# A change to a kernel

A Trainium2 kernel in raw Bass. Each change is traced through the code before it is run; then its result is given, and at the end why.

## The inputs

From the reference program:

~~~python
D_MODEL = 1024
BATCH = 1
SEQ = 256
DEPTH = 2
GRID_W = 64
CTX_LEN = 256
EPS = 1e-6
N_HEADS = 8
HEAD_DIM = 64
V_DIM = 2 * HEAD_DIM
QK_W = N_HEADS * 2 * HEAD_DIM
ATTN_W = N_HEADS * V_DIM
ROPE_HALF = HEAD_DIM // 2
ROPE_BASE = 10000.0
Q_BLOCK = 128
POOL_SIZES = (2, 4, 8, 16)
N_POOL_GROUPS = 4
POOL_W = D_MODEL
POOL_G = POOL_W // N_POOL_GROUPS
CONV_W = D_MODEL
CONV_K = 3
N_BRANCH = 3
N_MOD = 6
N_KEYS = 128
N_EXPERTS = N_KEYS * N_KEYS
PEER_HEADS = 8
PEER_TOPK = 16
PEER_QDIM = 256
PEER_HALF = PEER_QDIM // 2
PEER_CHUNK = 128
Q_OFF = 0
K_OFF = Q_OFF + QK_W
V_OFF = K_OFF + QK_W
POOL_OFF = V_OFF + ATTN_W
CIN_OFF = POOL_OFF + POOL_W
CB_OFF = CIN_OFF + CONV_W
CC_OFF = CB_OFF + CONV_W
GATE_OFF = CC_OFF + CONV_W
IN_W = GATE_OFF + N_BRANCH * D_MODEL
PLE_DIM = 256
MIX_WIDTH = D_MODEL
RET_HEAD_DIM = 128
RET_HEADS = (MIX_WIDTH // 2) // RET_HEAD_DIM
RET_WIDTH = RET_HEADS * RET_HEAD_DIM
MOBA_HEAD_DIM = 128
MOBA_WIDTH = MOBA_HEADS * MOBA_HEAD_DIM
def setup_inputs(seed=0):
    out = dict(first_inputs(seed))
    for name, value in second_inputs(seed + 1).items():
        if name != "x":
            out[name + "_2"] = value
    return out
def setup_inputs(seed=0):
    import zlib
    import numpy as np
    out = dict(_drawn_inputs(seed))
    spreads = {}
    factors = {'q_norm_g': 5.734,
     'k_norm_g': 5.631,
     'lam_vecs': 2.861,
     'attn_norm_g': 4.069,
     'pool_scale': 3.441,
     'norm_g_2': 2.954,
     'ret_norm_g_2': 6.261,
     'q_norm_g_2': 8.0,
     'k_norm_g_2': 8.0,
     'ple_norm_g_2': 15.82}
    for name, (base, spread) in spreads.items():
        noise = np.random.default_rng([zlib.crc32(name.encode()), seed]).standard_normal(out[name].shape)
        drawn = base * np.exp(spread * noise) if base else spread * noise
        out[name] = __import__('jax').numpy.asarray(drawn.astype(out[name].dtype))
    for name, factor in factors.items():
        out[name] = (out[name] * factor).astype(out[name].dtype)
    return out
~~~

## The kernel

This version passes the check below. Parts that the changes do not touch are left out, as marked.

~~~python
import itertools
import math
from contextlib import ExitStack
import numpy as np
import concourse.bass as bass
from concourse import mybir
F32 = mybir.dt.float32
U32 = mybir.dt.uint32
ALU = mybir.AluOpType
ACT = mybir.ActivationFunctionType
AX_X = mybir.AxisListType.X
P = 128
BANK = 512
D = 1024
KC = D // P
SEQ = 256
NT = 2
N_HEADS, HEAD_DIM = 8, 64
GRID_W = 64
EPS = 1e-6
POOL_SIZES = (2, 4, 8, 16)
K_OFF, V_OFF, POOL_OFF, CIN_OFF, GATE_OFF = 1024, 2048, 3072, 4096, 7168
N_EXPERTS, N_KEYS = 16384, 128
PEER_HEADS, TOPK = 8, 16
# ... lines 25 to 34 stand in the diff
N_BUCKETS, MAX_DISTANCE = 32, 2048
ROOT = math.sqrt(2.0 / math.pi)
class Counts:
# ... lines 38 to 42 left out
    def at(self, key):
# ... lines 44 to 47 left out
    def inc(self, ins, *key):
        self.n += self.step
        ins.then_inc(self.sem, self.step)
        if key:
            self.counts.put(key, self.n)
        return self.n
class Lane:
# ... lines 55 to 58 left out
    def beside(self):
        return Lane(self.name, self.e, self.ops, self.passed)
    def inc(self, ins, *key):
        self.last = self.ops.inc(ins, *key)
    def until(self, signal, value):
        if self.passed.get(signal, 0) < value:
            self.e.wait_ge(signal.sem, value)
            self.passed[signal] = value
    def wait_ge(self, of, *key):
        signal = of.ops if isinstance(of, Lane) else of
        self.until(signal, signal.counts.at(key))
# ... lines 70 to 74 left out
    def mark(self, *key):
        self.ops.counts.put(key, max(self.ops.n, 1))
def alone(program):
    for _ in program:
        pass
def together(main, sides):
    def items():
        for first, last, program in sides:
            for share in program:
                yield first + (last - first) * share
    side = items()
    due = next(side, None)
    for slot in main:
        while due is not None and due <= slot:
            due = next(side, None)
    while due is not None:
        due = next(side, None)
class Kernel:
    def __init__(self, nc, ctx, counts, dram):
        self.nc, self.d, self.counts = nc, dram, counts
        def signal(name, step):
            return Signal(ctx.enter_context(nc.semaphore(name)), counts, step)
# ... lines 97 to 100 left out
        self.sp = Lane("sp", nc.sync, signal("sp_ops", 1))
# ... lines 102 to 111 left out
        self.band_in = signal("band_landed", 16)
        self.keys_in = signal("keys_landed", 16)
        self.first_q_in = signal("first_query_weights_landed", 16)
        self.ahead_in = signal("ahead_landed", 16)
        self.tables_in = signal("tables_landed", 16)
        self.p_in = signal("p_landed", 16)
        self.stored = signal("stored", 16)
        self.mods_out = [signal(f"mods_stored{g}", 16) for g in range(3)]
# ... lines 120 to 126 stand in the diff
        self.slots = {call: {row: slot for row, (slot, _) in zip(self.peer_order(), plan)} for call, plan in self.plan_of.items()}
        def sb(name, *shape, dt=F32):
            return ctx.enter_context(nc.sbuf_tensor(name, [P, *shape], dt))
        self.h = sb("h", 4, D)
        self.xT = sb("xT", KC, BANK)
        self.w = [sb(f"w{s}", KC * BANK) for s in range(2)]
        self.big = sb("big", 4, 4 * D)
        self.merged = sb("merged", 4, D)
        self.bb = sb("bb", 16 * 256)
        self.bc = sb("bc", 6, D)
# ... lines 137 to 139 left out
        self.ident = sb("ident", P)
        self.rope = sb("rope", 2, 4, 32)
        self.small = sb("small", 640)
# ... lines 143 to 145 left out
        self.ps = ctx.enter_context(nc.psum_tensor("ps", [P, 8, BANK], F32))
# ... lines 147 to 149 left out
        self.mcol = self.small[:, 320:384]
# ... lines 151 to 156 left out
    def after(self, lane, stage):
        for e in self.engines:
            lane.wait_ge(e, "end", stage, e.name)
# ... lines 160 to 168 left out
    def load_row(self, sp, i, row, *key, dst=None):
        n = row.shape[-1]
        dst = self.bc[:, i, 0:n] if dst is None else dst
        self.row_in[i].inc(sp.e.dma_start(dst, row.broadcast_to((P, n))), "row", *key)
    def linear_load(self, sp, name, c, source, kc=KC, last=0):
        self.load_w(sp, c % 2, [(self.wk(c % 2, kc), source(c))], (name, "mm", c, last), name, c)
    def linear_sp(self, sp, name, chunks, source, kc=KC, last=0):
# ... lines 176 to 193 left out
    def transposed_pe(self, pe, name, src, n_tiles, banks=8, ready=None):
        for tile in range(n_tiles):
            if ready:
                ready(tile)
            for half in range(2):
                i = 2 * tile + half
                if i >= banks:
                    pe.wait_ge(self.act, name, "turned", i - banks)
# ... lines 202 to 205 left out
    def transposed_act(self, act, name, n_tiles, dst, banks=8):
# ... lines 207 to 216 left out
    def norm_act(self, act, name, tiles):
        junk = self.tmp[:, 0:2, :].rearrange("p a b -> p (a b)")
        for i, tile in enumerate(tiles):
            act.inc(act.x.activation(junk, self.h[:, tile, :], ACT.Square, accum_out=self.small[:, 8 + i:9 + i]))
        act.mark(name, "squares")
    def norm_pool(self, pool, name, n, col=8):
        s = self.small[:, col:col + n]
        pool.wait_ge(self.dve, name, "mean")
        pool.inc(pool.e.tensor_tensor(s, s, self.minus_half.broadcast_to((P, n)), ALU.pow), name, "rstd")
    def norm_dve(self, dve, name, tiles, dst, slots, modulated):
        n = len(tiles)
        gain = None
        if slots is not None:
            gain, shift = self.bc[:, slots[0], :], self.bc[:, slots[2], :]
            dve.wait_ge(self.row_in[slots[0]], "row", name, 0)
        if modulated:
            dve.wait_ge(self.row_in[slots[1]], "row", name, 1)
            dve.wait_ge(self.row_in[slots[2]], "row", name, 2)
            dve.inc(dve.x.scalar_tensor_tensor(out=gain, in0=self.bc[:, slots[1], :], scalar=1.0, in1=gain, op0=ALU.add, op1=ALU.mult))
        s = self.small[:, 8:8 + n]
        dve.wait_ge(self.act, name, "squares")
        dve.inc(dve.x.tensor_scalar(s, s, 1.0 / D, EPS, ALU.mult, ALU.add), name, "mean")
        dve.wait_ge(self.pool, name, "rstd")
        for i, tile in enumerate(tiles):
            rstd = self.small[:, 8 + i:9 + i]
# ... lines 242 to 252 left out
        for n, (row, dst) in enumerate(zip(rows, self.expert_rows())):
            self.load_row(sp, 3 + n, row, name, n, dst=dst)
    def expert_gain_dve(self, dve, name):
        gain, scale, _ = self.expert_rows()
        for i in range(3):
            dve.wait_ge(self.row_in[3 + i], "row", name, i)
        dve.inc(dve.x.scalar_tensor_tensor(out=gain, in0=scale, scalar=1.0, in1=gain, op0=ALU.add, op1=ALU.mult))
    def expert_norm_act(self, act, l, tile):
        act.wait_ge(self.dve, f"mix{l}", "added", tile)
        act.inc(act.x.activation(self.merged[:, tile, :], self.h[:, tile, :], ACT.Square, accum_out=self.small[:, 8 + tile:9 + tile]), f"norm2{l}0", "squares", tile)
    def expert_norm_pool(self, pool, name, tile):
        s = self.small[:, 8 + tile:9 + tile]
        pool.wait_ge(self.dve, name, "mean", tile)
        pool.inc(pool.e.tensor_tensor(s, s, self.minus_half, ALU.pow), name, "rstd", tile)
    def expert_norm_dve(self, dve, name, tile):
        s, out = self.small[:, 8 + tile:9 + tile], self.merged[:, tile, :]
        gain, _, shift = self.expert_rows()
        dve.wait_ge(self.act, name, "squares", tile)
        dve.inc(dve.x.tensor_scalar(s, s, 1.0 / D, EPS, ALU.mult, ALU.add), name, "mean", tile)
        dve.wait_ge(self.pool, name, "rstd", tile)
        dve.inc(dve.x.scalar_tensor_tensor(out=out, in0=self.h[:, tile, :], scalar=s, in1=gain, op0=ALU.mult, op1=ALU.mult))
        dve.inc(dve.x.tensor_tensor(out, out, shift, ALU.add), name, "normed", tile)
# ... lines 275 to 309 left out
        cT, slot, bank = self.small[:, 32:48], self.mod_slot[n], 6 + n % 2
# ... lines 311 to 327 left out
        ins = pe.e.matmul(self.ps[:, 6 + n % 2, P:P + 8], self.mrow[0:98, self.mod_place(n)], picked, start=True, stop=True)
        pe.inc(ins, "mod turned", n)
    def mod_out_act(self, act, n):
        l, c, at = n // 12, n % 12, self.mod_place(n)
# ... lines 332 to 346 left out
        first = 32 * (n // 12) + 8 * (n % 12)
        act.wait_ge(self.pe, "mod turned", n)
        act.inc(act.e.copy(self.mcol[:, first:first + 8], self.ps[:, 6 + n % 2, P:P + 8]), "mod column", n)
    def mod_columns_dve(self, dve, l):
        scale = self.mcol[:, 32 * l + 16:32 * l + 32].rearrange("p (k s) -> p k s", s=2)
        gain = self.small[:, 416 + 8 * l:424 + 8 * l].unsqueeze(2).broadcast_to((P, KC, 2))
        dve.wait_ge(self.bmod_in, "b_mod")
        dve.wait_ge(self.act, "mod column", 12 * l + 3)
        dve.inc(dve.x.scalar_tensor_tensor(out=scale, in0=scale, scalar=1.0, in1=gain, op0=ALU.add, op1=ALU.mult), "mod gain", l)
    def rstd_dve(self, dve, name, tiles, dst):
        n = len(tiles)
        s = self.small[:, 8:8 + n]
        dve.wait_ge(self.act, name, "squares")
        dve.inc(dve.x.tensor_scalar(s, s, 1.0 / D, EPS, ALU.mult, ALU.add), name, "mean")
        dve.wait_ge(self.pool, name, "rstd")
        for i, tile in enumerate(tiles):
            dve.inc(dve.x.tensor_scalar(dst(i), self.h[:, tile, :], self.small[:, 8 + i:9 + i], None, ALU.mult), name, "scaled", i)
# ... lines 364 to 395 left out
        dve.inc(dve.x.tensor_scalar(s, s, 1.0 / D, EPS, ALU.mult, ALU.add), name, "mean")
        dve.wait_ge(self.pool, name, "rstd")
        for tile in (2 * stream, 2 * stream + 1):
            dve.inc(dve.x.tensor_scalar(self.ba(tile), self.h[:, tile, :], self.small[:, 8 + tile:9 + tile], None, ALU.mult), name, "scaled", tile)
# ... lines 400 to 405 left out
                pe.wait_ge(self.dve, f"norm0{stream}", "scaled", tile)
# ... lines 407 to 426 left out
            pe.wait_ge(self.first_lane(k), f"norm0{tile // 2}", "modulated", k)
            return self.lhs(k, tile)
        return lhs
    def modulated_ready(self, pe, name):
        pe.wait_ge(self.act, name, "modulated", "act")
        pe.wait_ge(self.dve, name, "modulated", "dve")
# ... lines 433 to 497 left out
    def project_act(self, act, name, tiles, first, chunks, flip=0, beside=None):
# ... lines 499 to 558 left out
    def gated_sp(self, sp, l, branch, product, beside=None):
# ... lines 560 to 577 left out
    def gated_pe(self, pe, l, branch, tiles, product, beside=None):
# ... lines 579 to 613 left out
    def gated_act(self, act, l, branch, tiles, product, beside=None):
# ... lines 615 to 625 left out
    def gated_dve(self, dve, l, branch, tiles, product, first, scale_row=None, beside=None):
# ... lines 627 to 711 left out
        def scores(n):
            s, q = units[n % nu]
            pe.wait_ge(self.act, *key, "turned", n // nu, s, 1)
            if n >= 4:
                pe.wait_ge(self.act, *key, "o", n - 4)
            qkT = self.att_lane(s)
            for i in range(2):
                half = slice(64 * i, 64 * i + 64)
                ins = pe.e.matmul(self.ps[:, self.att_bank(n) + i, :], qkT[half, 0, q * P:(q + 1) * P], qkT[half, 1, :], start=True, stop=True)
            pe.inc(ins, *key, "scores", n)
# ... lines 722 to 752 left out
        scale = HEAD_DIM ** -0.5
# ... lines 754 to 792 left out
        bank = lambda n: 2 * ((n + 2) % 4)
        scale = HEAD_DIM ** -0.5
# ... lines 795 to 837 left out
            dve.inc(dve.x.tensor_scalar(ss, ss, 1.0 / P, EPS, ALU.mult, ALU.add), "att norm", l, tile, "mean")
            dve.wait_ge(self.pool, "att norm", l, tile, "rstd")
# ... lines 840 to 844 left out
            pool.wait_ge(self.dve, "att norm", l, tile, "mean")
            pool.inc(pool.e.tensor_tensor(ss, ss, self.minus_half.broadcast_to((P, 8)), ALU.pow), "att norm", l, tile, "rstd")
# ... lines 847 to 850 left out
        act.inc(act.x.activation(junk, self.h[:, tile, :], ACT.Square, accum_out=self.small[:, 8 + tile:9 + tile]), name, "squares", tile)
    def tile_mean_dve(self, dve, name, tile):
        s = self.small[:, 8 + tile:9 + tile]
        dve.wait_ge(self.act, name, "squares", tile)
        dve.inc(dve.x.tensor_scalar(s, s, 1.0 / D, EPS, ALU.mult, ALU.add), name, "mean", tile)
    def tile_rstd_pool(self, pool, name, tile):
        s = self.small[:, 8 + tile:9 + tile]
        pool.wait_ge(self.dve, name, "mean", tile)
        pool.inc(pool.e.tensor_tensor(s, s, self.minus_half, ALU.pow), name, "rstd", tile)
    def tile_normed_dve(self, dve, name, tile, gain=None):
        s, out, h = self.small[:, 8 + tile:9 + tile], self.merged[:, tile, :], self.h[:, tile, :]
        dve.wait_ge(self.pool, name, "rstd", tile)
# ... lines 863 to 866 left out
        dve.inc(ins, name, "normed", tile)
    def tile_turn_pe(self, pe, name, tile):
        for half in range(2):
# ... lines 870 to 872 left out
            pe.inc(ins, name, "turn", 2 * tile + half)
    def tile_turned_act(self, act, name, tile):
        for half in range(2):
            act.wait_ge(self.pe, name, "turn", 2 * tile + half)
            act.inc(act.e.copy(self.xT[:, 4 * half:4 * half + 4, tile * P:(tile + 1) * P],
                               self.ps[:, 4 + 2 * tile + half, :].rearrange("p (k t) -> p k t", k=4)), name, "turned", 2 * tile + half)
# ... lines 879 to 963 left out
        for half in range(2):
# ... lines 965 to 967 left out
            pe.inc(ins, f"mT{l}", "turn", 2 * tile + half)
# ... lines 969 to 971 left out
        pe.wait_ge(self.act, f"mT{l}", "turned", 2 * tile + 1)
# ... lines 973 to 984 left out
                pe.inc(ins, name, "gate", c, tile)
# ... lines 986 to 1033 left out
        for half in range(2):
            act.wait_ge(self.pe, f"mT{l}", "turn", 2 * tile + half)
            act.inc(act.e.copy(self.mixT()[:, 4 * half:4 * half + 4, tile * P:(tile + 1) * P],
                               self.ps[:, 4 + 2 * tile + half, :].rearrange("p (k t) -> p k t", k=4)), f"mT{l}", "turned", 2 * tile + half)
# ... lines 1038 to 1233 left out
    def layer1_dve(self, dve):
# ... lines 1235 to 1253 left out
        dve.wait_ge(self.row_in[3], "row", "pool scale", 1)
        for c in range(2):
            self.gate1_dve(dve, 2 + c)
            sg, scale = self.gate_rows(c), self.pool_scale1()[:, c * BANK:(c + 1) * BANK]
# ... lines 1258 to 1278 left out
    def aheadT(self):
        return self.merged[:, 0:2, :].rearrange("p a b -> p (a b)").rearrange("p (k t) -> p k t", k=KC)
    def ahead_w(self):
        return self.wk(0), self.w[1][:, 0:3 * D].rearrange("p (k g n) -> p k g n", k=KC, g=3)
    def ahead_prep_sp(self, sp):
        sp.wait_ge(self.pe, "peer00", "scores", STEPS - 1)
        rows = [self.d["norm2_g"][0:1, :], self.mod_row(0, 1, 3)(1), self.mod_row(0, 1, 3)(0)]
        for i, row in enumerate(rows):
            self.load_row(sp, 1 + i, row, "norm201", i, dst=self.bb[:, i * D:(i + 1) * D])
        sp.wait_ge(self.dve, "ctx", "conv", "all")
# ... lines 1289 to 1316 stand in the diff
    def ahead_sp(self, sp):
# ... lines 1318 to 1329 left out
    def ahead_gate_pe(self, pe):
        xT = self.aheadT()
# ... lines 1332 to 1359 left out
    def ahead_pe(self, pe):
        xT, place = self.aheadT(), self.ahead_place()
        proj_w, conv_w = self.ahead_w()
        for turn in range(KC):
            yield self.ahead_at(turn, 0)
            pe.wait_ge(self.w_in[0], "w", "ahead proj", turn)
            if turn:
                pe.wait_ge(self.dve, "ahead", "convolved", turn - 1)
            else:
                self.modulated_ready(pe, "norm10")
                pe.wait_ge(self.act, "peer01", "q out", 15)
            for i in range(2):
                for k in range(KC):
                    yield self.ahead_at(turn, (8 * i + k) / 40)
                    ins = pe.e.matmul(self.ps[:, 6 + i, :], xT[:, k, i * P:(i + 1) * P], proj_w[:, k, :], start=k == 0, stop=k == KC - 1)
                pe.inc(ins, "ahead", "proj", turn, i)
            pe.wait_ge(self.w_in[1], "w", "ahead conv", turn)
            for n, g in enumerate((2, 0, 1)):
                if n == 1:
                    pe.wait_ge(self.act, "ahead", "copied", turn)
                for k in range(KC):
                    if not k % 2:
                        yield self.ahead_at(turn, (16 + 6 * n + 0.75 * k) / 40)
                    ins = pe.e.matmul(place[g], conv_w[:, k, g, :], xT[:, k, :], start=k == 0, stop=k == KC - 1)
                pe.inc(ins, "ahead", "conv", turn, g)
        yield from self.ahead_gate_pe(pe)
# ... lines 1386 to 1427 left out
    def side_plan(self, name, stages, first, last):
        total = sum(time for _, time, _ in stages)
        plan, at, n = {"emptied": []}, first, 0
        for stage, time, by in stages:
# ... lines 1432 to 1434 left out
            at, n = at + length, n + len(by)
        self.plans[name] = plan
    def slot(self, name, stage, share, lag=0):
        at, length, _ = self.plans[name][stage]
# ... lines 1439 to 1653 left out
    def ctx_pe(self, pe):
        name, v = "ctx", self.ctx_views()
        lhs = lambda k, i: v["xT"][:, k, i * P:(i + 1) * P]
        yield self.slot(name, "q", 0)
        pe.wait_ge(self.act, "ctx xT")
        yield from self.side_linear_pe(pe, name, "q", 2, lhs)
        yield from self.ctx_att_pe(pe)
        yield from self.side_gated_pe(pe, name, "gate0", None, lhs, None)
        yield from self.side_conv_pe(pe, name, "conv", lambda k: v["xT"][:, k, :])
        yield from self.side_gated_pe(pe, name, "gate2", "conv", lhs, v["convT"], (self.dve, name, "conv", "all"))
        yield from self.side_linear_pe(pe, name, "pool", 2, lhs)
        yield self.slot(name, "band", 0)
        pe.wait_ge(self.act, name, "pooled in")
        pe.wait_ge(self.band_in, "ctx band")
        yield from self.side_band_pe(pe, name, "band", v["pooled_in"], v["band"])
        yield from self.side_gated_pe(pe, name, "gate1", "pool", lhs, v["convT"], (self.act, name, "pooled"))
        for n in range(4):
            yield self.slot(name, "turn", n / 4)
            if n == 0:
                pe.wait_ge(self.dve, name, "gate1", "merged", 1, 1)
            bank = self.side_take(pe, name, "turn", n)
            for j in range(4):
                c = 4 * (n % 2) + j
                ins = pe.e.transpose(self.ps[:, bank, j * P:(j + 1) * P], v["merged"][n // 2][:, c * P:(c + 1) * P], self.ident[:, :])
            pe.inc(ins, name, "turn", n)
        yield self.slot(name, "mix", 0)
        pe.wait_ge(self.act, name, "mT")
        yield from self.side_linear_pe(pe, name, "mix", 2, lhs)
# ... lines 1682 to 1783 left out
    def ctx_att_pe(self, pe):
        name, v = "ctx", self.ctx_views()
        cols = lambda head: slice(head * P, (head + 1) * P)
        def turn_qk(head):
            if head == 0:
                pe.wait_ge(self.dve, name, "q normed")
            bank = self.side_take(pe, name, "att", 3 * head)
# ... lines 1791 to 1794 left out
        def scores(u):
            head, i = u // 2, u % 2
            bank = self.side_take(pe, name, "att", 3 * head + 1 + i)
            pe.wait_ge(self.act, name, "qk turned", head)
            qkT = v["qkT"][head % 2]
            for a in range(2):
                half = slice(64 * a, 64 * a + 64)
                if a:
                    pe.wait_ge(pe, name, "half", u)
                ins = pe.e.matmul(self.ps[:, bank, a * SEQ:(a + 1) * SEQ], qkT[half, i * P:(i + 1) * P], qkT[half, SEQ:2 * SEQ], start=True, stop=True)
                pe.inc(ins, name, "scores" if a else "half", u)
        def turn(u):
            bank = self.side_bank(name, "att", 3 * (u // 2) + 1 + u % 2)
# ... lines 1808 to 1811 left out
        def output(u):
            bank = self.side_bank(name, "att", 3 * (u // 2) + 1 + u % 2)
# ... lines 1814 to 1829 left out
    def ctx_att_act(self, act):
        name, v = "ctx", self.ctx_views()
        bank = lambda u: self.side_bank(name, "att", 3 * (u // 2) + 1 + u % 2)
# ... lines 1833 to 1863 left out
    def ctx_att_dve(self, dve):
        name, v = "ctx", self.ctx_views()
        lam = self.small[:, 80:84]
        for u in range(16):
            i = u % 2
            m, e, bank = v["m"][i], v["e"][i], self.side_bank(name, "att", 3 * (u // 2) + 1 + i)
            yield self.ctx_unit_slot(u, 1)
            dve.wait_ge(self.pe, name, "scores", u)
# ... lines 1872 to 1887 left out
        for n in range(4):
            yield self.slot(name, "gate0", 0.3, 4)
            dve.wait_ge(self.pool, name, "o rstd")
            dve.inc(dve.x.tensor_tensor(o(n), o(n), ss[:, 4 * n:4 * n + 4].unsqueeze(2).broadcast_to((P, 4, P)), ALU.mult))
            dve.inc(dve.x.tensor_tensor(o(n), o(n), v["att_gain"].unsqueeze(1).broadcast_to((P, 4, P)), ALU.mult))
    def peer_views(self):
# ... lines 1894 to 1897 left out
        v = dict(cand=flat[:, 0:256], cand2=flat[:, 256:512], hot=flat[:, 512:1024].rearrange("p (i k j) -> p i k j", i=2, k=TOPK),
# ... lines 1899 to 1906 left out
                 xT=self.tmp2[:, :, :].rearrange("p a b -> p (a b)").rearrange("p (k t) -> p k t", k=KC),
# ... lines 1908 to 1910 left out
    def peer_order(self):
        order = [("u", e) for e in range(PART)]
        for part in range(PARTS):
            for i in range(0, PART, 2):
                order += [("v", PART * part + i), ("v", PART * part + i + 1)]
                if part + 1 < PARTS:
# ... lines 1917 to 1943 stand in the diff
        both = [(i, 0, 2) for i in range(4, 16)]
        return [(i, 0, 1) for i in range(4)] + both[:2] + [(i, 1, 2) for i in range(4)] + both[2:]
    def ahead_of(self, stream, step):
        if step:
# ... lines 1948 to 1954 stand in the diff
        return max(n for n, (i, t0, t1) in enumerate(self.query_items(stream)) if i in chosen and t0 <= tile < t1)
    def pairs(self, part):
        return slice(part % 4 * PART, part % 4 * PART + PART)
    def peer_sp(self, sp, l, stream, row):
        name = f"peer{l}{stream}"
        for c in range(4):
            last = self.last_query(stream, range(4 * c, 4 * c + 4), 1)
# ... lines 1962 to 1973 stand in the diff
                self.load_row(sp, n + 1, self.d["norm_g_2"][n:n + 1, :], f"norm2nd{n}", 0, dst=self.gain2(n))
    def token_bank(self, half):
        return (0, 1, 5, 6)[half]
    def peer_pe(self, pe, l, stream):
        name, p = f"peer{l}{stream}", self.peer_views()
        ring = self.slots[l, stream]
        items = self.query_items(stream)
        def tokens_turned(tile):
# ... lines 1982 to 1986 left out
            pe.wait_ge(self.act, f"{name} xT", "turned", 2 * tile + 1)
        def query(n):
            i, t0, t1 = items[n]
            c, g = i // 4, i % 4
            if stream or n > 1:
                pe.wait_ge(self.w_in[c % 2], "w", name, c)
                w = self.wk(c % 2)
            else:
                pe.wait_ge(self.first_q_in, "first wq", l)
                w = self.first_w()
            if n >= 3:
                pe.wait_ge(self.act, name, "q out", n - 3)
            for k in range(KC):
                ins = pe.e.matmul(self.ps[:, 5 + n % 3, t0 * P:t1 * P], w[:, k, g * P:(g + 1) * P], p["xT"][:, k, t0 * P:t1 * P],
                                  start=k == 0, stop=k == KC - 1)
            pe.inc(ins, name, "q", n)
        def scores(step):
            tile, head = step // PEER_HEADS, step % PEER_HEADS
            pe.wait_ge(self.act, name, "q out", self.last_query(stream, (2 * head, 2 * head + 1), tile))
            pe.wait_ge(self.keys_in, f"peer{l}0", "keys")
            if step:
                pe.wait_ge(self.dve, name, "ranked", step - 1)
            if step >= 3 and step % 2:
                pe.wait_ge(self.dve, name, "eidxT", step // 2 - 1)
            elif step >= 4:
                pe.wait_ge(self.dve, name, "diag", step // 2 - 2)
            for i in range(2):
                g = 2 * head + i
                ins = pe.e.matmul(p["score"][:, i * P:(i + 1) * P], p["qT"][:, tile, g, :], p["keys"][:, g * P:(g + 1) * P], start=True, stop=True)
            pe.inc(ins, name, "scores", step)
        def turn(src, dst):
            for j in range(4):
                ins = pe.e.matmul(dst[32 * j:32 * j + 32, :], src, self.ident[:, j:P:4], start=True, stop=True)
# ... lines 2020 to 2025 left out
        def turn_weights(part):
# ... lines 2027 to 2032 stand in the diff
                for j in range(4):
                    first = (4 * (half % 2) + j) * P
# ... lines 2035 to 2052 stand in the diff
            for n in range(2, 4):
                query(n)
            scores(1)
            pe.wait_ge(self.dve, f"norm2{l}0", "normed", 1)
            tokens_turned(1)
        paced = self.query_order(stream)
        for at, (kind, e) in enumerate(self.peer_order()):
            yield at
            part, n = e // PART, e % PART
# ... lines 2062 to 2067 stand in the diff
                    scores(step + 2)
                if k == at_turn and step % 2 == 0:
# ... lines 2070 to 2072 left out
                turn_weights(part)
            if n == 1:
# ... lines 2075 to 2080 stand in the diff
                    for j in range(2):
                        if not half:
                            pe.wait_ge(self.gathered[slots[j]], name, "v", e - 1 + j)
# ... lines 2084 to 2090 left out
    def peer_act(self, act, l, stream):
        name, p = f"peer{l}{stream}", self.peer_views()
        def tokens_turned(tile):
            for half in range(2):
                act.wait_ge(self.pe, f"{name} xT", "turn", 2 * tile + half)
                act.inc(act.e.copy(p["xT"][:, 4 * half:4 * half + 4, tile * P:(tile + 1) * P],
                                   self.ps[:, (2 if tile else 4) + half, :].rearrange("p (k t) -> p k t", k=4)), f"{name} xT", "turned", 2 * tile + half)
        def query(n):
            i, t0, t1 = self.query_items(stream)[n]
            act.wait_ge(self.pe, name, "q", n)
            act.inc(act.e.copy(p["qT"][:, t0:t1, i, :], self.ps[:, 5 + n % 3, t0 * P:t1 * P].rearrange("p (t n) -> p t n", n=P)), name, "q out", n)
        if stream:
            for half in range(4):
                act.wait_ge(self.pe, f"{name} xT", "turn", half)
# ... lines 2105 to 2118 stand in the diff
                query(n)
            self.gate_exp_act(act, name, p, 0)
            for n in range(2, 4):
                query(n)
# ... lines 2123 to 2125 left out
        for at, (kind, e) in enumerate(self.peer_order()):
            yield at
            if kind == "u":
                for q in paced.get(e, ()):
# ... lines 2130 to 2135 stand in the diff
                    act.wait_ge(self.dve, name, "inner", e // PART)
                    if e >= PART:
                        act.wait_ge(self.pe, name, "weights turned", e // PART - 1)
                    act.inc(act.e.activation(p["g2"], p["g1"], ACT.Tanh), name, "tanh", e // PART)
                if l and e == 168:
                    act.wait_ge(self.dve, name, "summed h", 0)
# ... lines 2142 to 2153 left out
    def route_dve(self, dve, l, name, p, step):
        tile, cols = step // PEER_HEADS, slice(step % PEER_HEADS * TOPK, step % PEER_HEADS * TOPK + TOPK)
        dve.wait_ge(self.pe, name, "scores", step)
# ... lines 2157 to 2180 left out
        row = p["row"]
# ... lines 2182 to 2197 left out
    def diag_dve(self, dve, name, p, part):
        dve.wait_ge(self.pe, name, "weights turned", part)
        if part >= 2:
            dve.wait_ge(self.pe, name, "sum", 16 * (part - 2) + 15)
# ... lines 2202 to 2206 left out
    def summed_dve(self, dve, name, p, tile, t, h):
        dve.wait_ge(self.row_in[0], "row", name, "gate")
        dve.wait_ge(self.pe, name, "sum", 64 * tile + 63)
        for half in range(2):
            c = slice(half * BANK, (half + 1) * BANK)
            dve.inc(dve.x.tensor_tensor(t[:, c], self.ps[:, 2 + half, :], self.bc[:, 0, c], ALU.mult))
        dve.mark(name, "summed", tile)
        for half in range(2):
            c = slice(half * BANK, (half + 1) * BANK)
            dve.inc(dve.x.tensor_tensor(h[:, c], h[:, c], t[:, c], ALU.add))
        dve.mark(name, "summed h", tile)
    def peer_dve(self, dve, l, stream):
        name, p = f"peer{l}{stream}", self.peer_views()
# ... lines 2220 to 2230 stand in the diff
        if not stream:
            self.mix_residual_dve(dve, l, 1, 0)
            if l:
                self.bias_dve(dve)
# ... lines 2235 to 2243 stand in the diff
            if kind == "v":
                if e % PART == 0:
# ... lines 2246 to 2253 stand in the diff
                if not step:
                    routing = itertools.chain(self.route_dve(dve, l, name, p, 1), routing)
            slot = self.slots[l, stream]["u", e]
            dve.wait_ge(self.gathered[slot], name, "u", e)
            if e % P == 0:
                dve.until(dve.ops, dve.last)
            row = self.ring_row(slot)
# ... lines 2261 to 2265 left out
            if step % 2 == 0 and k == self.ahead_of(stream, step)[2]:
                dve.wait_ge(self.pe, name, "experts turned", part)
                if part >= 2:
                    dve.wait_ge(self.pe, name, "sum", 16 * (part - 2) + 15)
# ... lines 2270 to 2272 left out
            if l and e == 200:
                dve.wait_ge(self.row_in[1], "row", "norm2nd0", 0)
                self.tile_normed_dve(dve, "norm2nd0", 0, self.gain2(0))
            if e % PART == PART - 1:
# ... lines 2277 to 2303 stand in the diff
                if e % TOPK == 0:
                    pool.wait_ge(self.dve, name, "experts", e // TOPK)
                table, index = self.d["u"], p["eidx"][tile][:, e % P:e % P + 1]
            else:
# ... lines 2308 to 2310 left out
                table, index = self.d["v"], p["eidxT"][part % 2][:, i:i + 1]
# ... lines 2312 to 2348 left out
    def second_setup_act(self, act):
        b4 = self.bias.rearrange("p (h q k) -> p h q k", h=4, q=2)
        for qt in range(2):
            for a in range(2):
                act.wait_ge(self.pe, "bias mm", qt, a)
                act.inc(act.e.copy(b4[:, 2 * a:2 * a + 2, qt, :], self.ps[:, 4 + 2 * qt + a, :].rearrange("p (h k) -> p h k", h=2)), "bias", qt, a)
    def second_setup_pool(self, pool):
        b4 = self.bias.rearrange("p (h q k) -> p h q k", h=4, q=2)
        for qt in range(2):
            pool.wait_ge(self.act, "bias", qt, 1)
            pool.inc(pool.e.affine_select(out=b4[:, :, qt, :], in_=b4[:, :, qt, :], compare_op=ALU.is_ge, fill=NEG_INF, base=qt * P,
                                          pattern=[[0, 4], [-1, SEQ]], channel_multiplier=1), "masked", qt)
    def in2_cols(self, c):
        part, turn, s = (0, c // 2, c % 2) if c < 4 else (1, c % 2, (c - 4) // 2)
        first = turn * 2048 + part * 1024 + s * BANK
# ... lines 2364 to 2371 stand in the diff
        self.in2_sp(sp, i, range(2))
        if i == 0:
            self.after(sp, "peer10")
# ... lines 2375 to 2396 left out
    def second_pe(self, pe, i):
        if not i:
            pe.wait_ge(self.dve, "norm2nd0", "normed", 0)
            self.tile_turn_pe(pe, "x2T0", 0)
        pe.wait_ge(self.act, f"x2T{i}", "turned", 1)
        for c, t in self.in2_order():
# ... lines 2403 to 2411 left out
            if (c, t) == (0, 0):
                pe.wait_ge(self.dve, f"norm2nd{i}", "normed", 1)
# ... lines 2414 to 2430 left out
        pe.wait_ge(self.dve, f"norm ple{i}", "normed", 0)
# ... lines 2432 to 2436 left out
        pe.wait_ge(self.dve, f"norm ple{i}", "normed", 1)
# ... lines 2438 to 2443 left out
        if not i:
            pe.wait_ge(self.dve, "norm2nd1", "normed", 0)
# ... lines 2446 to 2682 left out
    def ret_squares_act(self, act, i, pair):
        act.wait_ge(self.dve, "heads", i, pair, "centred")
        if pair:
            act.wait_ge(self.dve, "ret norm", i, 0, "mean")
        act.inc(act.e.activation(self.mrow[:, :].rearrange("p (t n) -> p t n", t=2), self.merged[:, 0:2, pair * 256:(pair + 1) * 256],
                                 ACT.Square), "heads", i, pair, "squares")
    def heads2_softmax_dve(self, dve, i, pair):
        key = ("heads", i, pair)
        for s in range(2):
# ... lines 2692 to 2694 left out
            dve.wait_ge(self.pe, *key, "scores", s)
# ... lines 2696 to 2718 left out
    def heads2_dve(self, dve, i):
# ... lines 2720 to 2722 left out
        dve.wait_ge(self.row_in[4 + i], "row", "ret gain", i)
# ... lines 2724 to 2734 left out
    def ret_centred_dve(self, dve, i, pair):
        x = self.ret_pair(pair)
        mean = self.small[:, 392 + 4 * pair:396 + 4 * pair].rearrange("p (t s) -> p t s", t=2)
# ... lines 2738 to 2741 left out
    def ret_squares_dve(self, dve, i, pair):
        ss = self.small[:, 384 + 4 * pair:388 + 4 * pair]
        dve.wait_ge(self.act, "heads", i, pair, "squares")
        dve.inc(dve.x.reduce_sum(ss, self.mrow[:, :].rearrange("p (a d) -> p a d", d=P), AX_X))
        dve.inc(dve.x.tensor_scalar(ss, ss, 1.0 / P, EPS, ALU.mult, ALU.add), "ret norm", i, pair, "mean")
    def ret_scaled_dve(self, dve, i, pair):
        dve.wait_ge(self.pool, "ret norm", i, pair, "rstd")
# ... lines 2749 to 2759 left out
    def program_sp(self):
# ... lines 2761 to 2772 left out
        for t in range(2):
            sp.wait_ge(self.dve, "second h", 1, t)
            self.stored.inc(sp.e.dma_start(self.d["out"].rearrange("b (t p) d -> p (b t) d", p=P)[:, t, :], self.h[:, t, :]), "out", t)
        sp.wait_ge(self.stored, "out", 1)
# ... lines 2777 to 2784 stand in the diff
        self.end(pe, "peer10")
        self.second_pe(pe, 0)
# ... lines 2787 to 2917 left out
~~~

## The check

Each version is built for the chip and then run in the instruction-level simulator with its race detector on. The run must end, and the outputs must be finite and agree with the reference within bounds. A version can fail by a data race, a semaphore race, a deadlock, NaN or inf, wrong values, a read of memory that it has not written, or a refusal by the build. The simulator fills memory that was never written with NaN and refuses most reads of bytes that still belong to an earlier tile.

## Change 1, to the kernel above

~~~diff
--- before.py
+++ after.py
@@ -25,10 +25,10 @@
 STEPS = 2 * PEER_HEADS
 RING, LAG = 16, 2
 RING_BESIDE = 10
-WIDE, WIDE_FROM, WIDE_TO = 8, 40, 464
-QUERY_PACE, QUERY_PACE_1 = 1.6, 2.6
+QUERY_PACE, QUERY_PACE_1 = 1.6, 2.0
 AHEAD_TURN, AHEAD_GATE = 24, 14
 PART, PARTS = 32, 8
+EARLY_Q, PREP_AT = (489, 491, 493, 500, 504), (17, 21)
 RET_HEADS = 4
 AHEAD_GATES = 4
 NEG_INF = -1e30
@@ -120,7 +120,7 @@
         self.proj_out = signal("proj_stored", 16)
         self.conv_out_sem = signal("conv_stored", 16)
         self.gate_in = [signal(f"gate_rows_landed{c}", 16) for c in range(2)]
-        self.gathered = [signal(f"gathered{s}", 16) for s in range(RING + WIDE)]
+        self.gathered = [signal(f"gathered{s}", 16) for s in range(RING)]
         self.w_release, self.mod_slot = [None] * 4, {}
         self.plans, self.beside_call = {}, {}
         self.plan_of = {call: self.ring_plan(*call) for call in ((0, 0), (0, 1), (1, 0))}
@@ -1289,28 +1289,31 @@
         self.taps_in.inc(sp.e.dma_start(self.small[:, 288:312].rearrange("p (k t) -> p k t", t=3), self.d["conv_w"][1]), "taps", 1)
     def ahead_row(self, t):
         return self.tmp[:, 2 * t:2 * t + 2, :].rearrange("p a b -> p (a b)")
-    def ahead_prep_pe(self, pe):
-        for k in range(KC):
+    def ahead_prep_pe(self, pe, turn):
+        if turn:
+            pe.wait_ge(self.act, "norm10", "half modulated", "act")
+            pe.wait_ge(self.dve, "norm10", "half modulated", "dve")
+        for k in range(4 * turn, 4 * turn + 4):
             for t in range(2):
                 if not k:
                     pe.wait_ge(self.dve, "norm10", "scaled", t)
                 first = k % 2 * SEQ + t * P
-                ins = pe.e.transpose(self.ps[:, k // 2, first:first + P], self.ahead_row(t)[:, k * P:(k + 1) * P], self.ident[:, :])
+                ins = pe.e.transpose(self.ps[:, 2 + k // 2 % 2, first:first + P], self.ahead_row(t)[:, k * P:(k + 1) * P], self.ident[:, :])
             if k % 2:
                 pe.inc(ins, "norm10", "turn", k // 2)
-    def ahead_modulated(self, lane, banks):
+    def ahead_modulated(self, lane, turn):
         lane.wait_ge(self.dve, "mod gain", 1)
-        for bank in banks:
-            lane.wait_ge(self.pe, "norm10", "turn", bank)
-            for k in (2 * bank, 2 * bank + 1):
-                at = 32 + 2 * k
-                shift, gain = self.mcol[:, at:at + 1], self.mcol[:, at + 16:at + 17]
-                out, turned = self.aheadT()[:, k, :], self.ps[:, bank, k % 2 * SEQ:(k % 2 + 1) * SEQ]
-                if lane is self.act:
-                    lane.inc(lane.e.activation(out, turned, ACT.Identity, scale=gain, bias=shift))
-                else:
-                    lane.inc(lane.e.tensor_scalar(out, turned, gain, shift, ALU.mult, ALU.add))
-        lane.mark("norm10", "modulated", lane.name)
+        side = 0 if lane is self.act else 1
+        lane.wait_ge(self.pe, "norm10", "turn", 2 * turn + side)
+        for k in (4 * turn + 2 * side, 4 * turn + 2 * side + 1):
+            at = 32 + 2 * k
+            shift, gain = self.mcol[:, at:at + 1], self.mcol[:, at + 16:at + 17]
+            out, turned = self.aheadT()[:, k, :], self.ps[:, 2 + side, k % 2 * SEQ:(k % 2 + 1) * SEQ]
+            if lane is self.act:
+                lane.inc(lane.e.activation(out, turned, ACT.Identity, scale=gain, bias=shift))
+            else:
+                lane.inc(lane.e.tensor_scalar(out, turned, gain, shift, ALU.mult, ALU.add))
+        lane.mark("norm10", "modulated" if turn else "half modulated", lane.name)
     def ahead_at(self, turn, share):
         g = max(turn - KC, 0)
         return (AHEAD_TURN * (min(turn, KC) + share * (turn < KC)) + AHEAD_GATE * (g + share * (turn >= KC))) / (AHEAD_TURN * KC + AHEAD_GATE * AHEAD_GATES)
@@ -1917,27 +1920,20 @@
                     order += [("u", PART * (part + 1) + i), ("u", PART * (part + 1) + i + 1)]
         return order
     def ring_plan(self, l, stream):
-        free = [(slot, None) for slot in range(RING_BESIDE if (l, stream) == (0, 0) else RING)]
+        order = self.peer_order()
+        if stream:
+            free = [(slot, None) for slot in range(RING_BESIDE, RING)]
+            free += [(at % RING_BESIDE, ("peer00", at)) for at in range(len(order) - RING_BESIDE, len(order))]
+        else:
+            free = [(slot, None) for slot in range(RING if l else RING_BESIDE)]
         plan = []
-        for at in range(len(self.peer_order())):
-            if l and at == WIDE_FROM:
-                free = [(RING + i, "queries") for i in range(WIDE)] + free
-            if l and at == WIDE_TO:
-                free = [(slot, before) for slot, before in free if slot < RING]
+        for at in range(len(order)):
             slot, before = free.pop(0)
             plan.append((slot, before))
-            free.append((slot, at))
+            free.append((slot, (f"peer{l}{stream}", at)))
         return plan
     def ring_row(self, slot):
-        if slot < RING:
-            return self.big[:, slot // 4, slot % 4 * D:(slot % 4 + 1) * D]
-        slot -= RING
-        return self.w[slot // 4][:, slot % 4 * D:(slot % 4 + 1) * D]
-    def wide_emptied(self, lane, half):
-        order, name = self.peer_order(), "peer10"
-        places = [at for at, (slot, _) in enumerate(self.plan_of[1, 0]) if slot >= RING and (slot - RING) // 4 == half]
-        lane.wait_ge(self.dve, name, "dot", max(order[at][1] for at in places if order[at][0] == "u"))
-        lane.wait_ge(self.pe, name, "sum", max(order[at][1] for at in places if order[at][0] == "v") // 2)
+        return self.big[:, slot // 4, slot % 4 * D:(slot % 4 + 1) * D]
     def query_items(self, stream):
         if stream:
             return [(i, 0, 2) for i in range(16)]
@@ -1948,7 +1944,7 @@
             return 2, 8, 12
         return 4 if stream else 8, 14, 15
     def query_order(self, stream):
-        first = 6 if stream else 4
+        first = 4
         n, pace = len(self.query_items(stream)), QUERY_PACE_1 if stream else QUERY_PACE
         return {e: [q for q in range(first, n) if int((q - first) * pace) == e] for e in range(PART)}
     def last_query(self, stream, chosen, tile):
@@ -1962,12 +1958,12 @@
             self.load_w(sp, c % 2, [(self.wk(c % 2), self.columns("peer_wq", l, c))], (name, "q", last), name, c)
             if c == 0 and l:
                 self.bias_sp(sp)
-            if c == 1:
-                if stream:
-                    sp.wait_ge(self.dve, "peer00", "summed", 1)
-                else:
-                    sp.wait_ge(self.dve, f"norm2{l}{stream}", "normed")
+            if c == 1 and not stream:
+                sp.wait_ge(self.dve, f"norm2{l}{stream}", "normed")
                 self.load_row(sp, 0, row(5), name, "gate")
+        if stream:
+            sp.wait_ge(self.dve, "peer00", "summed", 1)
+            self.load_row(sp, 0, row(5), name, "gate")
         if l:
             sp.wait_ge(self.pe, name, "q", len(self.query_items(stream)) - 1)
             for n in range(2):
@@ -2027,6 +2023,7 @@
             pe.wait_ge(self.dve, name, "weights", part)
             pe.inc(turn(p["g2"], p["turnedW"]), name, "weights turned", part)
         if stream:
+            yield EARLY_Q[0]
             pe.wait_ge(self.dve, f"norm2{l}{stream}", "normed")
             pe.wait_ge(self.dve, "peer00", "dot", 2 * P - 1)
             for half in range(4):
@@ -2035,18 +2032,18 @@
                     ins = pe.e.transpose(self.ps[:, self.token_bank(half), j * P:(j + 1) * P], self.merged[:, 2 + half // 2, first:first + P], self.ident[:, :])
                 pe.inc(ins, f"{name} xT", "turn", half)
             pe.wait_ge(self.act, f"{name} xT", "turned", 3)
+            for n in range(4):
+                yield EARLY_Q[1 + n]
+                query(n)
+                if n % 2:
+                    scores(n // 2)
+            yield None
         else:
             pe.wait_ge(self.dve, f"norm2{l}0", "normed", 0)
             tokens_turned(0)
-        for n in range(2):
-            query(n)
-        scores(0)
-        if stream:
-            for n in range(2, 6):
+            for n in range(2):
                 query(n)
-            scores(1)
-            self.ahead_prep_pe(pe)
-        else:
+            scores(0)
             self.mix_product_pe(pe, l, 1, 1)
             if l:
                 pe.wait_ge(self.dve, "line")
@@ -2062,6 +2059,8 @@
             if kind == "u":
                 for q in paced.get(e, ()):
                     query(q)
+                if stream and e in PREP_AT:
+                    self.ahead_prep_pe(pe, PREP_AT.index(e))
                 step, k = e // TOPK, e % TOPK
                 at_scores, at_turn, _ = self.ahead_of(stream, step)
                 if k == at_scores and step + 2 < STEPS:
@@ -2075,6 +2074,9 @@
                 pe.wait_ge(self.dve, name, "diag", part)
                 if part == 4:
                     pe.wait_ge(self.dve, name, "summed", 0)
+                if stream and not part:
+                    pe.wait_ge(self.dve, "peer00", "summed", 1)
+                    self.modulated_ready(pe, "norm10")
             if n % 2:
                 m, slots = n // 4, [ring["v", e - 1 + j] for j in range(2)]
                 for half in range(2):
@@ -2105,14 +2107,11 @@
                 k, t = 4 * (half % 2), half // 2 * P
                 act.inc(act.e.copy(p["xT"][:, k:k + 4, t:t + P], self.ps[:, self.token_bank(half), :].rearrange("p (k t) -> p k t", k=4)),
                         f"{name} xT", "turned", half)
-            act.wait_ge(self.dve, "peer00", "summed h", 1)
-            self.norm_act(act, "norm10", [0, 1])
-            for n in range(4):
+            for n in range(2):
                 query(n)
             self.gate_exp_act(act, name, p, 0)
-            for n in range(4, 6):
+            for n in range(2, 4):
                 query(n)
-            self.ahead_modulated(act, (0, 1))
         else:
             tokens_turned(0)
             for n in range(2):
@@ -2130,6 +2129,11 @@
                     query(q)
                 if e == (5 if stream else 6):
                     self.gate_exp_act(act, name, p, 1)
+                if stream and e == 6:
+                    act.wait_ge(self.dve, "peer00", "summed h", 1)
+                    self.norm_act(act, "norm10", [0, 1])
+                if stream and e in PREP_AT:
+                    self.ahead_modulated(act, PREP_AT.index(e))
                 if e % TOPK == 11 and e // TOPK + 2 < STEPS:
                     self.gate_exp_act(act, name, p, e // TOPK + 2)
                 if e % PART == PART - 1:
@@ -2220,11 +2224,7 @@
         def tokens(tile):
             for half in range(2):
                 dve.inc(dve.x.tensor_copy(self.ps[:, half, :], self.merged[:, 2 * stream + tile, half * BANK:(half + 1) * BANK]))
-        if stream:
-            self.mod_columns_dve(dve, 1)
-            self.rstd_dve(dve, "norm10", [0, 1], self.ahead_row)
-            dve.inc(dve.x.memset(self.bc[:, 5, BANK:BANK + SEQ + 2], 0.0))
-        else:
+        if not stream:
             tokens(0)
             for a in range(2):
                 dve.inc(dve.x.memset(p["diag"][a], 0.0))
@@ -2235,9 +2235,6 @@
         alone(self.route_dve(dve, l, name, p, 0))
         if not stream:
             self.mix_last_dve(dve, l)
-        if stream:
-            self.ahead_modulated(dve, (2, 3))
-            dve.wait_ge(self.act, "norm10", "modulated", "act")
         routing = iter(())
         for at, (kind, e) in enumerate(self.peer_order()):
             yield at
@@ -2246,8 +2243,12 @@
                     self.diag_dve(dve, name, p, e // PART)
                 continue
             tile, part, step, k = e // P, e // PART, e // TOPK, e % TOPK
+            if stream and not e:
+                dve.wait_ge(self.act, f"{name} xT", "turned", 3)
             if e == P or stream and not e:
                 tokens(tile)
+            if stream:
+                self.ahead_prep_dve(dve, p, e)
             if k == 0:
                 alone(routing)
                 routing = self.route_dve(dve, l, name, p, step + 2) if step + 2 < STEPS else iter(())
@@ -2277,27 +2278,41 @@
                 self.gelu_dve(dve, name, p, part, routing)
                 if part == 4:
                     self.summed_dve(dve, name, p, 0, self.merged[:, 2 * stream, :], self.h[:, 2 * stream, :])
-        self.summed_dve(dve, name, p, 1, self.merged[:, 2 * stream + 1, :], self.h[:, 2 * stream + 1, :])
+        if l or stream:
+            self.summed_dve(dve, name, p, 1, self.merged[:, 2 * stream + 1, :], self.h[:, 2 * stream + 1, :])
+    def ahead_prep_dve(self, dve, p, e):
+        if e == 6:
+            self.summed_dve(dve, "peer00", p, 1, self.merged[:, 1, :], self.h[:, 1, :])
+            self.mod_columns_dve(dve, 1)
+            dve.inc(dve.x.memset(self.bc[:, 5, BANK:BANK + SEQ + 2], 0.0))
+        elif e == 9:
+            s = self.small[:, 8:10]
+            dve.wait_ge(self.act, "norm10", "squares")
+            dve.inc(dve.x.tensor_scalar(s, s, 1.0 / D, EPS, ALU.mult, ALU.add), "norm10", "mean")
+        elif e in (14, 15):
+            t = e - 14
+            dve.wait_ge(self.pool, "norm10", "rstd")
+            dve.inc(dve.x.tensor_scalar(self.ahead_row(t), self.h[:, t, :], self.small[:, 8 + t:9 + t], None, ALU.mult), "norm10", "scaled", t)
+        elif e - 1 in PREP_AT:
+            self.ahead_modulated(dve, PREP_AT.index(e - 1))
     def peer_pool(self, pool, l, stream):
         name, p = f"peer{l}{stream}", self.peer_views()
         order, plan = self.peer_order(), self.plan_of[l, stream]
-        if stream:
-            self.norm_pool(pool, "norm10", 2)
         for at, (kind, e) in enumerate(order):
             yield at
+            if stream and at == 16:
+                self.norm_pool(pool, "norm10", 2)
             tile, part, (slot, before) = e // P, e // PART, plan[at]
             if at == 4 and not stream:
                 self.expert_norm_pool(pool, f"norm2{l}0", 1)
             if at == 6 and not stream:
                 pool.wait_ge(self.pe, f"mix{l}", "mm", 1, 1)
-            if before == "queries":
-                pool.wait_ge(self.pe, name, "q", len(self.query_items(stream)) - 1)
-            elif before is not None:
-                held, b = order[before]
+            if before is not None:
+                held, b = order[before[1]]
                 if held == "u":
-                    pool.wait_ge(self.dve, name, "dot", b)
+                    pool.wait_ge(self.dve, before[0], "dot", b)
                 else:
-                    pool.wait_ge(self.pe, name, "sum", b // 2)
+                    pool.wait_ge(self.pe, before[0], "sum", b // 2)
             if kind == "u":
                 if l and e == 192:
                     self.tile_rstd_pool(pool, "norm2nd0", 0)
@@ -2364,8 +2379,6 @@
         return slice(first, first + BANK)
     def in2_sp(self, sp, i, chunks):
         for c in chunks:
-            if not i and c < 2:
-                self.wide_emptied(sp, c)
             self.load_w(sp, c % 2, [(self.wk(c % 2), self.columns("w_in_2", i, self.in2_cols(c).start // BANK))], (f"in2{i}", "mm", c, 1), f"in2{i}", c)
     def second_sp(self, sp, i):
         d, g = self.d, self.small[:, 128:384]
@@ -2777,8 +2790,9 @@
     def program_pe(self):
         pe = self.pe
         self.layer0_pe(pe)
-        together(self.peer_pe(pe, 0, 0), [(0, 1, self.ctx_pe(pe.beside()))])
-        together(self.peer_pe(pe, 0, 1), [(25, 512, self.ahead_pe(pe.beside()))])
+        second = self.peer_pe(pe, 0, 1)
+        together(self.peer_pe(pe, 0, 0), [(0, 1, self.ctx_pe(pe.beside())), (0, 1, itertools.takewhile(lambda at: at is not None, second))])
+        together(second, [(25, 512, self.ahead_pe(pe.beside()))])
         self.end(pe, "peer01")
         self.layer1_pe(pe)
         alone(self.peer_pe(pe, 1, 0))
~~~

### Trace

1. Hunks in order.
- Constants: WIDE* removed, QUERY_PACE_1 = 2.0, EARLY_Q and PREP_AT added.
- `gathered` shrinks to 16 semaphores.
- `ahead_prep_pe`/`ahead_modulated` split into two turns on PSUM banks 2 and 3 (previously 0 to 3).
- `ring_plan`: `before` becomes (call, position); peer01 starts on slots 10..15, then peer00's last ten. The `w` rows leave the ring and `wide_emptied` goes.
- `query_order` starts at 4 for both streams.
- `peer_sp`: peer01's gate row loads after all four weight chunks.
- `peer_pe`: peer01's token turns, queries 0..3 and scores 0, 1 become yields at 489..504, ended by `yield None`; preps at e=17, 21; new waits before the first sum.
- `peer_act`: early queries 0..3, norm at e=6, modulation at 17, 21.
- `peer_dve`: tokens wait for "turned" 3; peer00's last `summed_dve` moves to peer01's e=6; mean, scaling and modulation at 9, 14, 15, 18, 22.
- `peer_pool`: norm at position 16, waits use `before[0]`.
- `in2_sp` loses a wait; `program_pe` runs the head of `second` beside peer00.

2. Generator mechanics. `items()` exhausts `ctx_pe`, then takes 489, 491, 493, 500, 504 (first 0, last 1). `takewhile` swallows None, and `together(second, ...)` resumes after it, so each part of `second` is issued once. A late ctx only delays the head.

3. Is position 489 late enough for banks 0 and 1? The order has 32 + 7·64 + 32 = 512 entries, with u 255 at 479. PE waits `"peer00", "dot", 2 * P - 1`, so DVE's reads of the tokens are over. Banks 5 and 6 rest on `norm201` "normed", the same wait as before. Query 0 uses bank 5 and query 1 bank 6, after `"turned", 3`; query 3 returns to bank 5 after "q out" 0.

4. `scores(0)` at 493 has no step-dependent wait. Could it overwrite turned weights of peer00 part 7? DVE runs diag 7 at position 480, later than dot 255, so the dot wait alone is insufficient. Main PE waits `"diag", part` at n == 1, position 481, ahead of 489 in the same queue. Closed.

5. PE blocks at 504 on scores(1): "q out" 3 and "ranked" 0. ACT copies q 0 and 1, does `gate_exp_act` 0, then q 2 and 3; DVE supplies route 0. Does DVE need a peer00 sum first? Its final `summed_dve` no longer runs in peer00 (`if l or stream`). The printed DVE start of peer01 has no wait on sum 127, so no cycle shows; program_dve itself is left out.

6. Ring. With ten slots peer00 gives position p slot p % 10. peer01 positions 0..5 take 10..15; position 6 takes slot 2 from 502 (v 246) and waits sum 123; position 15 takes slot 1 from 511 (v 255) and waits sum 127. Position 16 reuses slot 10 after peer01 dot 0. Each refill follows the reader, which itself waited on the slot's `gathered` count, so one semaphore never has two pending gathers. Slots 10..15 belonged to ctx; Pool's first gather waits experts 0, which follow scores 0 and `norm201`.

7. Removing DVE's wait for sum 127 before peer01 exposes peer01's parts 0 and 1, which lack the `if part >= 2` waits. Is `eidxT[0]` rewritten while a peer00 gather reads it? `ahead_of` gives 15 at step 0, so the write is at e=15; `summed_dve` waited sum 127 at e=6. Part 1's write and both diag writes are later still. The late wait stands in for the old one.

8. `summed_dve("peer00", p, 1, ...)` reads banks 2 and 3, `bc[:,0]` and uses `merged[:,1]`. PE's prep writes banks 2 and 3 at e=17 only after "scaled" (DVE e=14, 15). The gate row load waits "summed" 1. `aheadT` lies over merged 0 and 1; ACT writes it after "turn", which follows "scaled". h is read by ACT after "summed h" 1. All ordered.

9. Prep by hand. Turn 0: k=0,1 to bank 2, k=2,3 to bank 3, counts 0 and 1. ACT takes turn 0 on bank 2, DVE turn 1 on bank 3: no shared bank. Turn 1: k=4..7 on the same banks after both "half modulated" marks; counts 2 and 3. Columns `k%2*SEQ` agree on both sides. The first sums, also in banks 2 and 3, wait `modulated_ready`. PSUM reads and writes by two engines on one bank and quadrant must be semaphore-ordered, as the Trainium skill's PSUM page states; these are.

10. Cycles inside e=0..22. DVE e=9 waits squares from ACT e=6; ACT first needs queries to q 7 and gate_exp 1 at e=5. PE reaches e=6 past `scores(2)` at e=4, which waits "ranked" 1. Does route 1 reach those points before DVE's e=9? It is chained first at e=0, but the advance per step is left out; the retained ACT slot at e=5 and PE slot at 4 match a quick route 1, without proving it. Then Pool position 16 waits mean, DVE e=14 waits rstd, PE e=17 waits scaled, DVE e=18 waits turn 1, PE e=21 waits both halves, DVE e=22 waits turn 3: strictly forward.

11. Weights: queries 4..15 fall at e = 0, 2, ..., 22. Chunk 2's load waits q 3, chunk 3's q 7 (e=6); SP then waits summed at e=6. q 8 at e=8 finds chunk 2 independent of that wait. `ahead_pe` begins at 25, after q 15.

12. `tmp` now stays live from e=6 to 21: squares junk, then `ahead_row`. DVE scales after rstd, after both squares, so that overlay is ordered. Another writer of tmp in the dot lines is not shown. Small columns 8 and 9: ACT writes after "summed h" 1, behind norm201 in use.

13. `tokens(0)` writes banks 0 and 1 at e=0 after ACT "turned" 3. In peer10 the wide rows are gone; `in2_sp` loads still go through `load_w` with its release key, so the removed wait had only the gathered rows to protect.

14. Weighing: the riskiest new access is peer01's work starting while peer00's sums still run, closed by sum 127 at e=6, ahead of e=15 and the bank 2/3 prep. The residual risk is the e=9 wait cycle and an unseen tmp writer. The forecast is a pass.

Verdict before the run: it passes the check (chance of passing: 76 in 100).

### Result

The version passed the check. It also gave the right result on a Trainium2 chip.

## Why change 1 passed

A near version deadlocked:

~~~text
DeadlockException: Deadlock detected!
simulate(): machine quiescent with 47 timeline(s) still parked — deadlock:
  core 0 I-12570: parked on SemWait { wait: SyncWait { sync_type: semaphore, id: 101, ant_name: Some("act_ops"), wait_mode: sem_ge_imm, wait_value: Some(369), wait_reg: None }, receive_overhead_ns: 11 }
  core 0 I-18597: parked on SemWait { wait: SyncWait { sync_type: semaphore, id: 102, ant_name: Some("dve_ops"), wait_mode: sem_ge_imm, wait_value: Some(1381), wait_reg: None }, receive_overhead_ns: 8 }
[cut]
~~~

From that version to this one:

~~~diff
--- before.py
+++ after.py
@@ -26,5 +26,5 @@
 RING, LAG = 16, 2
 RING_BESIDE = 10
-QUERY_PACE, QUERY_PACE_1 = 1.6, 2.6
+QUERY_PACE, QUERY_PACE_1 = 1.6, 2.0
 AHEAD_TURN, AHEAD_GATE = 24, 14
 PART, PARTS = 32, 8
~~~

The easiest place to break is where `ahead_pe` joins peer01's queue. `together(second, [(25, 512, ...)])` runs the side program when the main one yields 25. Its first turn issues `pe.wait_ge(self.act, "peer01", "q out", 15)` on the PE queue, so query 15 must already stand there.

`query_order` now starts at `first = 4` for both streams. With `QUERY_PACE_1` at 2.0, q 15 falls at int(11 × 2.0) = 22, three positions early. That constant keeps the version right.

The near version differs only in pace 2.6. Its q 13, 14 and 15 fall at 23, 26 and 28. PE would wait at 25 for an ACT copy whose matmul lies behind that wait in the same queue. The message names no engine or key, and the `dve_ops` 1381 wait is likely a consequence.

The kernel before the change had pace 2.6 too, but `first = 6` for this stream put q 15 at int(9 × 2.6) = 23.

The deciding rule comes from the code: a wait in one engine's instruction stream must not stand ahead of the work that satisfies it.

The trace in hindsight. The forecast was right. Step 11 decided the case: queries 4..15 at 0, 2, ..., 22, and "`ahead_pe` begins at 25, after q 15". It recounts, though it does not quote the "q out" 15 wait, and step 14 ranks peer01's early start as riskier. Step 5 rested on the left-out program_dve, step 10 on the left-out advance of route 1, and step 12 on unseen writers of tmp. The pass settles all three for the simulator: no cycle at e=9 and no conflicting tmp writer was met. The right result on the chip agrees, without proving every ordering there.

To carry over. When paced work moves to a new starting index beside a second program on the same engine, recompute the position of its last item and compare it with the position where the second program's first wait on that item is issued.
